# Rebalancing work across engines: finer slices of the HGRN output gating, its split moved inside the attention loop, earlier start of the output projection, earlier first U-tile splits, and Pool split work spread between its other steps

A Trainium2 kernel in raw Bass, reviewed for correctness before it was run.

## The reference

~~~python
import jax, jax.numpy as jnp
from jax import lax
import numpy as np
D_MODEL = 1024
BATCH = 1
SEQ = 512
DEPTH = 1
N_META = 16
BLOCK = 128
N_PAD = BLOCK - N_META
HG_HEADS = 4
HG_DK = 128
HG_DV = 128
HG_WIDTH = HG_HEADS * HG_DK
AT_QHEADS = 8
AT_KVHEADS = 2
AT_GROUP = AT_QHEADS // AT_KVHEADS
AT_HDIM = 64
AT_WIDTH = AT_QHEADS * AT_HDIM
AT_KV_WIDTH = AT_KVHEADS * AT_HDIM
WINDOW = 128
IN_COLS = 4 * HG_WIDTH + AT_WIDTH + 2 * AT_KV_WIDTH + 2 * D_MODEL
PK_HEADS = 8
N_KEYS = 128
N_EXPERTS = N_KEYS * N_KEYS
D_QUERY = 256
D_HALF = D_QUERY // 2
TOPK = 16
TOK_BLOCK = 256
EPS = 1e-6
kernel_name = "hybrid_hgrn2_swa_sink_peer_block"
def _rmsnorm(x, g):
    xf = x.astype(jnp.float32)
    y = xf * lax.rsqrt(jnp.mean(xf * xf, axis=-1, keepdims=True) + EPS)
    return (y * g.astype(jnp.float32)).astype(x.dtype)
def _hgrn2(q, f_logit, v, lb):
    B, L = q.shape[:2]
    lb = lb.reshape(HG_HEADS, HG_DK).astype(jnp.float32)
    f = lb + (1.0 - lb) * jax.nn.sigmoid(f_logit.astype(jnp.float32))
    logf = jnp.log(f)
    k = 1.0 - f
    pad = ((0, 0), (N_PAD, 0), (0, 0), (0, 0))
    qf = jnp.pad(q.astype(jnp.float32), pad)
    logf = jnp.pad(logf, pad)
    k = jnp.pad(k, pad)
    vf = jnp.pad(v.astype(jnp.float32), pad)
    nc = (L + N_PAD) // BLOCK
    def to_chunks(t):
        return t.reshape(B, nc, BLOCK, HG_HEADS, t.shape[-1]).transpose(1, 0, 3, 2, 4)
    causal = jnp.tril(jnp.ones((BLOCK, BLOCK), dtype=bool))[:, :, None]
    def step(S, inp):
        qc, lc, kc, vc = inp
        A = jnp.cumsum(lc, axis=2)
        diff = A[:, :, :, None, :] - A[:, :, None, :, :]
        decay = jnp.where(causal, jnp.exp(jnp.where(causal, diff, 0.0)), 0.0)
        scores = jnp.einsum('bhtsd,bhsd->bhts', qc[:, :, :, None, :] * decay, kc)
        o = (jnp.einsum('bhts,bhse->bhte', scores, vc)
             + jnp.einsum('bhtd,bhde->bhte', qc * jnp.exp(A), S))
        A_end = A[:, :, -1:, :]
        S = (jnp.exp(A_end[:, :, 0, :])[..., None] * S
             + jnp.einsum('bhsd,bhse->bhde', kc * jnp.exp(A_end - A), vc))
        return S, o
    S0 = jnp.zeros((B, HG_HEADS, HG_DK, HG_DV), jnp.float32)
    _, o = lax.scan(step, S0, (to_chunks(qf), to_chunks(logf), to_chunks(k), to_chunks(vf)))
    o = o.transpose(1, 0, 3, 2, 4).reshape(B, nc * BLOCK, HG_HEADS, HG_DV)
    return o[:, N_PAD:]
def _swa_sinks(q, k, v, sinks):
    B, L = q.shape[:2]
    P = L + N_PAD
    nb = P // BLOCK
    pad = ((0, 0), (N_PAD, 0), (0, 0), (0, 0))
    qb = jnp.pad(q, pad).reshape(B, nb, BLOCK, AT_KVHEADS, AT_GROUP, AT_HDIM)
    kp = jnp.pad(k, pad).reshape(B, nb, BLOCK, AT_KVHEADS, AT_HDIM)
    vp = jnp.pad(v, pad).reshape(B, nb, BLOCK, AT_KVHEADS, AT_HDIM)
    def band(t):
        prev = jnp.pad(t, ((0, 0), (1, 0), (0, 0), (0, 0), (0, 0)))[:, :-1]
        return jnp.concatenate([prev, t], axis=2)
    kb, vb = band(kp), band(vp)
    km, vm = k[:, :N_META], v[:, :N_META]
    scale = AT_HDIM ** -0.5
    s_band = jnp.einsum('bnqhgd,bnshd->bnhgqs', qb, kb).astype(jnp.float32) * scale
    s_meta = jnp.einsum('bnqhgd,bmhd->bnhgqm', qb, km).astype(jnp.float32) * scale
    qpos = jnp.arange(nb * BLOCK).reshape(nb, BLOCK) - N_PAD
    kpos = qpos[:, :1] - BLOCK + jnp.arange(2 * BLOCK)[None, :]
    band_mask = ((kpos[:, None, :] >= N_META)
                 & (kpos[:, None, :] <= qpos[:, :, None])
                 & (qpos[:, :, None] - kpos[:, None, :] < WINDOW))
    meta_mask = jnp.arange(N_META)[None, None, :] <= qpos[:, :, None]
    neg = jnp.finfo(jnp.float32).min
    s_band = jnp.where(band_mask[None, :, None, None], s_band, neg)
    s_meta = jnp.where(meta_mask[None, :, None, None], s_meta, neg)
    s_sink = jnp.broadcast_to(
        sinks.reshape(AT_KVHEADS, AT_GROUP).astype(jnp.float32)[None, None, :, :, None, None],
        s_band.shape[:-1] + (1,))
    p = jax.nn.softmax(jnp.concatenate([s_band, s_meta, s_sink], axis=-1), axis=-1)
    p_band = p[..., :2 * BLOCK].astype(v.dtype)
    p_meta = p[..., 2 * BLOCK:2 * BLOCK + N_META].astype(v.dtype)
    o = (jnp.einsum('bnhgqs,bnshd->bnqhgd', p_band, vb)
         + jnp.einsum('bnhgqm,bmhd->bnqhgd', p_meta, vm))
    return o.reshape(B, P, AT_WIDTH)[:, N_PAD:]
def _peer(h, w_q, subkeys, u, v):
    B, L, D = h.shape
    T = B * L
    Tp = -(-T // TOK_BLOCK) * TOK_BLOCK
    t = jnp.pad(h.reshape(T, D), ((0, Tp - T), (0, 0))).reshape(Tp // TOK_BLOCK, TOK_BLOCK, D)
    def block(xb):
        q = (xb @ w_q).reshape(TOK_BLOCK, PK_HEADS, 2, D_HALF)
        s = jnp.einsum('thcd,hcnd->thcn', q, subkeys).astype(jnp.float32)
        sv, si = lax.top_k(s, TOPK)
        cand = sv[:, :, 0, :, None] + sv[:, :, 1, None, :]
        cand_idx = si[:, :, 0, :, None] * N_KEYS + si[:, :, 1, None, :]
        top_s, pos = lax.top_k(cand.reshape(TOK_BLOCK, PK_HEADS, TOPK * TOPK), TOPK)
        idx = jnp.take_along_axis(cand_idx.reshape(TOK_BLOCK, PK_HEADS, TOPK * TOPK), pos, axis=-1)
        g = jax.nn.softmax(top_s, axis=-1)
        a = jax.nn.gelu(jnp.einsum('td,thkd->thk', xb, u[idx]).astype(jnp.float32), approximate=False)
        w = (g * a).astype(xb.dtype)
        return jnp.einsum('thk,thkd->td', w, v[idx])
    out = lax.map(block, t)
    return out.reshape(Tp, D)[:T].reshape(B, L, D)
def setup_inputs(seed: int = 0) -> dict:
    key = jax.random.key(seed)
    ks = jax.random.split(key, 17)
    f32 = jnp.float32
    nrm = lambda k, shape, s: jax.random.normal(k, shape, f32) * s
    return {
        "x": nrm(ks[0], (BATCH, SEQ, D_MODEL), 1.0),
        "meta_tokens": nrm(ks[1], (N_META, D_MODEL), 1.0),
        "mix_norm_g": 1.0 + nrm(ks[2], (DEPTH, D_MODEL), 0.02),
        "w_in": nrm(ks[3], (DEPTH, D_MODEL, IN_COLS), D_MODEL ** -0.5),
        "b_gate": nrm(ks[4], (DEPTH, 2 * D_MODEL), 0.02),
        "hg_lb_logits": nrm(ks[5], (DEPTH + 1, HG_WIDTH), 0.1),
        "hg_norm_g": 1.0 + nrm(ks[6], (DEPTH, HG_HEADS * HG_DV), 0.02),
        "attn_sinks": nrm(ks[7], (DEPTH, AT_QHEADS), 0.5),
        "w_branch_hg": nrm(ks[8], (DEPTH, HG_HEADS * HG_DV, D_MODEL), (HG_HEADS * HG_DV) ** -0.5),
        "w_branch_attn": nrm(ks[9], (DEPTH, AT_WIDTH, D_MODEL), AT_WIDTH ** -0.5),
        "w_out": nrm(ks[10], (DEPTH, D_MODEL, D_MODEL), D_MODEL ** -0.5),
        "ffn_norm_g": 1.0 + nrm(ks[11], (DEPTH, D_MODEL), 0.02),
        "peer_w_q": nrm(ks[12], (DEPTH, D_MODEL, PK_HEADS * D_QUERY), D_MODEL ** -0.5),
        "peer_subkeys": nrm(ks[13], (DEPTH, PK_HEADS, 2, N_KEYS, D_HALF), D_HALF ** -0.5),
        "peer_u": nrm(ks[14], (DEPTH, N_EXPERTS, D_MODEL), D_MODEL ** -0.5),
        "peer_v": nrm(ks[15], (DEPTH, N_EXPERTS, D_MODEL), 0.5),
        "final_norm_g": 1.0 + nrm(ks[16], (D_MODEL,), 0.02),
    }
def reference(x, meta_tokens, mix_norm_g, w_in, b_gate, hg_lb_logits, hg_norm_g, attn_sinks,
              w_branch_hg, w_branch_attn, w_out, ffn_norm_g, peer_w_q, peer_subkeys,
              peer_u, peer_v, final_norm_g):
    B = x.shape[0]
    h = jnp.concatenate(
        [jnp.broadcast_to(meta_tokens[None].astype(x.dtype), (B, N_META, D_MODEL)), x], axis=1)
    L = h.shape[1]
    lbs = jnp.cumsum(jax.nn.softmax(hg_lb_logits.astype(jnp.float32), axis=0), axis=0)
    sizes = (HG_WIDTH, HG_WIDTH, HG_WIDTH, HG_HEADS * HG_DV, AT_WIDTH, AT_KV_WIDTH, AT_KV_WIDTH, D_MODEL, D_MODEL)
    offsets = [int(o) for o in np.cumsum(sizes)[:-1]]
    for l in range(DEPTH):
        y = _rmsnorm(h, mix_norm_g[l])
        z = y @ w_in[l]
        hq, hf, hi, hgate, aq, ak, av, ga, gb = jnp.split(z, offsets, axis=-1)
        o_hg = _hgrn2(hq.reshape(B, L, HG_HEADS, HG_DK), hf.reshape(B, L, HG_HEADS, HG_DK),
                      hi.reshape(B, L, HG_HEADS, HG_DV), lbs[l])
        o_hg = _rmsnorm(o_hg, hg_norm_g[l].reshape(HG_HEADS, HG_DV)).astype(h.dtype)
        o_hg = o_hg.reshape(B, L, HG_HEADS * HG_DV) * jax.nn.silu(hgate)
        o_at = _swa_sinks(aq.reshape(B, L, AT_QHEADS, AT_HDIM), ak.reshape(B, L, AT_KVHEADS, AT_HDIM),
                          av.reshape(B, L, AT_KVHEADS, AT_HDIM), attn_sinks[l])
        gl = (jnp.concatenate([ga, gb], axis=-1) + b_gate[l]).astype(jnp.float32)
        g_hg = jax.nn.sigmoid(gl[..., :D_MODEL]).astype(h.dtype)
        g_at = jax.nn.sigmoid(gl[..., D_MODEL:]).astype(h.dtype)
        m = g_hg * (o_hg @ w_branch_hg[l]) + g_at * (o_at @ w_branch_attn[l])
        h = h + m @ w_out[l]
        h = h + _peer(_rmsnorm(h, ffn_norm_g[l]), peer_w_q[l], peer_subkeys[l], peer_u[l], peer_v[l])
    return _rmsnorm(h, final_norm_g)[:, N_META:]
_drawn_inputs = setup_inputs
def setup_inputs(seed=0):
    import zlib
    import numpy as np
    out = dict(_drawn_inputs(seed))
    spreads = {}
    factors = {'b_gate': 4.14, 'hg_norm_g': 2.715, 'attn_sinks': 61.629, 'final_norm_g': 8.19}
    for name, (base, spread) in spreads.items():
        noise = np.random.default_rng([zlib.crc32(name.encode()), seed]).standard_normal(out[name].shape)
        drawn = base * np.exp(spread * noise) if base else spread * noise
        out[name] = __import__('jax').numpy.asarray(drawn.astype(out[name].dtype))
    for name, factor in factors.items():
        out[name] = (out[name] * factor).astype(out[name].dtype)
    return out
~~~

## The kernel before

This version passed the check below.

Parts that the change does not touch are left out, as marked.

~~~python
from contextlib import ExitStack
import concourse.bass as bass
from concourse import mybir
F32 = mybir.dt.float32
F32R = mybir.dt.float32r
U32 = mybir.dt.uint32
ALU = mybir.AluOpType
ACT = mybir.ActivationFunctionType
AX_X = mybir.AxisListType.X
P = 128
D = 1024
DC = D // P
TOK = 512
TT = TOK // P
META = 16
LEN = META + TOK
EPS = 1e-6
HH = 4
CH = 32
HALF = CH // 2
NCH = TOK // CH
NBLK = LEN // HALF
TINY = 1e-37
AQ = 8
HD = 64
BAND = 2 * P
KEYS = BAND + META
HIDDEN = -1e30
RH = 8
RS = 2 * RH
NK = 128
TOP = 16
PAIRS = [TOP // (a + 1) for a in range(TOP)]
STARTS = [sum(PAIRS[:a]) for a in range(TOP)]
CAND = sum(PAIRS)
LOWEST = -3.0e38
Z_META = 10
Z_REST = 12
N_Z = Z_META + Z_REST
N_GATE = 16
T_GATE = N_Z
T_BRANCH = T_GATE + N_GATE
T_OUT = T_BRANCH + DC
T_KEYS = T_OUT + DC
T_WQ = T_KEYS + 2
N_TILES = T_WQ + RS
GRP = 4
NGRP = NK // GRP
GT = 64
NPIECE = TOK // GT
BATCH = 8
EARLY_TOP, EARLY_GATES, EARLY_LAST = 4, 2, 2
EARLY = EARLY_TOP + EARLY_GATES + EARLY_LAST
SPILLED = EARLY - 2
NEARLY = EARLY * GRP
NTOP = EARLY_TOP * GRP
NLAST = NEARLY - EARLY_LAST * GRP
assert EARLY_GATES * GRP == NPIECE and EARLY_LAST == 2
EI_POOL = 6
GATES_HG = 6
GATES_AT = 9
assert NCH * GATES_HG + TT * AQ * GATES_AT == N_GATE * 3 * DC
GATES_AT0 = NCH * GATES_HG
V_SPLITS = ((0, 1), (2,), (3,), ())
SPLIT = (("hi", "hi"), ("hi", "lo"), ("lo", "hi"))
# ... lines 66 to 77 left out
def build(nc, xT, x, params, sinks, ffn_g, final_g, wstream, uT, v, gates_dram, early_dram, out):
    ctx = ExitStack()
    with ctx:
        BASE = 16512
        def at(name, shape, dt, offset):
            return nc.alloc_sbuf_tensor_at(name, shape, dt, offset=BASE + offset)
        def sem(name):
            return ctx.enter_context(nc.semaphore(name))
# ... lines 86 to 181 left out
        ps = ctx.enter_context(nc.psum_tensor("ps", [P, 8, 512], F32))
# ... lines 183 to 189 left out
        S = {n: sem(n) for n in names.split()}
# ... lines 191 to 197 left out
        def _(sp):
# ... lines 199 to 209 left out
            for k in range(2):
                sp.wait_ge(S["w_lo"], N_TILES - 1 + k)
                sp.dma_start(uraw[:, k, :], uT[k]).then_inc(u_in[k], 16)
            with sp.Fori(1, NTOP // 2 + 2, 1) as it:
                for k in range(2):
                    sp.wait_ge(S["u_lo"], it * 2 + (k - 1))
                    sp.dma_start(uraw[:, k, :], uT[bass.ds(it * 2 + k, 1)].rearrange("o p d -> p (o d)")
                                 ).then_inc(u_in[k], 16)
            for c in range(NPIECE):
                if c:
                    n = NTOP + 3 + c
                    sp.wait_ge(S["u_lo"], n - 1)
                    sp.dma_start(uraw[:, n % 2, :], uT[n]).then_inc(u_in[n % 2], 16)
                sp.wait_ge(S["g_out"], (c + 1) * GT // 4)
                sp.dma_start(gates_dram[:, c].rearrange("g j r -> j g r"),
# ... lines 225 to 228 left out
            def early_groups(it):
                for s in range(2):
# ... lines 231 to 238 left out
                    sp.dma_start(vraw[:], v[bass.ds(g * GRP, GRP)].rearrange("i j d -> j i d")).then_inc(S["v_in"], 16)
            sp.wait_ge(u_in[0], (NLAST + 4) * 8 + 16)
            early_groups(0)
            for k in range(2):
# ... lines 243 to 247 left out
            for n in (2, 3):
                sp.wait_ge(S["u_lo"], NEARLY + n - 1)
                sp.dma_start(uraw[:, n % 2, :], uT[NEARLY + n]).then_inc(u_in[n % 2], 16)
            def load_v(g):
                sp.wait_ge(S["v_lo"], g * GRP)
                sp.dma_start(vraw[:], v[bass.ds(g * GRP, GRP)].rearrange("i j d -> j i d")).then_inc(S["v_in"], 16)
            def period(g, s, more=True):
                if isinstance(g, int) and g == EARLY:
                    load_v(g)
                if more:
                    for b in range(GRP):
                        sp.wait_ge(S["u_lo"], g * GRP + (GRP + b - 1))
                        sp.dma_start(uraw[:, b % 2, :], uT[bass.ds(g * GRP + (GRP + b), 1)]
                                     .rearrange("o p d -> p (o d)")).then_inc(u_in[b % 2], 16)
                        if b == 1:
                            need(sp, S["prod_ok"], g * GRP)
# ... lines 264 to 279 left out
        def _(pool):
# ... lines 281 to 299 left out
            def split_lo(n, k, dst):
                pool.wait_ge(S["w_hi"], n + 1)
                pool.tensor_tensor(dst["lo"], raw[:, k, :], dst["hi"].bitcast(F32), ALU.subtract).then_inc(S["w_lo"], 1)
            def slot(k):
                return {part: w[part][:, k, :] for part in w}
            for k in range(2):
                split_lo(k, k, slot(k))
            def scale_blocks(first, last, dst, shift, copied, ok):
                with pool.Fori(first // 2, last // 2, 1) as it:
                    for k in range(2):
                        own = dst[:, bass.ds(it * 2 + (k - shift), 1)]
                        split_lo(it * 2 + (k + 2), k, slot(k))
                        pool.wait_ge(S[copied], it * 2 + (k + 1 - (T_GATE if dst is gates else 0)))
                        pool.tensor_tensor(own, own, rstd[:].unsqueeze(1), ALU.mult).then_inc(S[ok], 1)
            pool.wait_ge(S["rstd_ok"], 1)
            scale_blocks(0, 4, zm[:, :, META:LEN], 0, "z_copied", "z_out")
# ... lines 316 to 318 left out
            scale_blocks(T_GATE, T_BRANCH, gates, T_GATE, "gate_copied", "gate_out")
            with pool.Fori(T_BRANCH // 2 + 1, T_KEYS // 2, 1) as it:
                for k in range(2):
                    split_lo(it * 2 + k, k, slot(k))
            for k in range(2):
                split_lo(T_KEYS + k, k, {p: keys[p][:, k * RH:(k + 1) * RH, :].rearrange("p r n -> p (r n)") for p in keys})
            with pool.Fori(T_WQ // 2, N_TILES // 2, 1) as it:
                for k in range(2):
                    split_lo(it * 2 + k, k, slot(k))
            def u_split(n):
                pool.wait_ge(S["u_hi"], n + 1)
                pool.tensor_tensor(uw["lo"][:, n % 2, :], uraw[:, n % 2, :], uw["hi"][:, n % 2, :].bitcast(F32),
                                   ALU.subtract).then_inc(S["u_lo"], 1)
            for n in range(NTOP // 2):
                u_split(n)
            pool.wait_ge(S["pos_ok"], 1)
            chain.done(pool.tensor_copy(ei[:], key_step(0, 0)))
            for a in range(1, EI_POOL):
                if a % 2:
                    u_split(NTOP // 2 + a // 2)
                chain.done(pool.tensor_scalar(tmp_i[:], pos[:], float(STARTS[a]), None, ALU.is_ge))
                chain.done(pool.tensor_tensor(tmp_i[:], tmp_i[:], key_step(0, a), ALU.mult))
                ins = pool.tensor_tensor(ei[:], ei[:], tmp_i[:], ALU.add)
                if a < EI_POOL - 1:
                    chain.done(ins)
            ins.then_inc(S["ei_ok"], 1)
            for n in range(NTOP // 2 + EI_POOL // 2, NTOP + 2):
                u_split(n)
            def weigh(it):
                for c in range(2):
                    for s in range(GT // BATCH):
                        batch = it * (2 * GT // BATCH) + (c * GT // BATCH + s)
                        pool.wait_ge(S["hotj_ok"], batch + 1)
                        need(pool, S["g_mm"], it * (2 * GT // 4) + (c * GT // 4 + 2 * s - 2))
                        pool.tensor_tensor(hot_g[:, s % 2], hot_j[:, s % 2], cols[:, 2, bass.ds(batch * BATCH, BATCH)]
                                           .unsqueeze(2).to_broadcast([P, BATCH, NK]), ALU.mult).then_inc(S["hotg_ok"], 1)
                        if s == 4 and not (isinstance(it, int) and it * 2 + c == 0):
                            pool.wait_ge(S["u_hi"], it * 2 + (NTOP + 2 + c))
                            pool.tensor_tensor(uw["lo"][:, 1 - c, :], uraw[:, 1 - c, :], uw["hi"][:, 1 - c, :].bitcast(F32),
                                               ALU.subtract).then_inc(S["u_lo"], 1)
            pool.wait_ge(S["col_ok"], 3)
            weigh(0)
            with pool.Fori(1, NPIECE // 2, 1) as it:
                weigh(it)
            for n in range(NLAST + 1, NEARLY + 2):
                u_split(n)
        def transposed_dst(n):
            if n < 4:
                return vnat[:, n, :]
            if n == 4:
                return avnat[:].rearrange("p t c -> p (t c)")
            return knat[:, n - 5, :] if n < 9 else kmeta[:]
        def transposed_src(n):
            dst = transposed_dst(n)
            return ps[0:dst.shape[0], 2 + n % 2, 0:dst.shape[1]]
        def turned_hT(part, n):
            return hT[part][:, n % 2 * 4:(n % 2 + 1) * 4, n // 2 * P:(n // 2 + 1) * P]
        @block.scalar
        def _(act):
            def split_hi(n, k, dst=None):
# ... lines 379 to 381 left out
                elif n >= T_WQ:
                    act.wait_ge(S["w_used"], n - 3)
                act.activation(w["hi"][:, k, :] if dst is None else dst, raw[:, k, :], ACT.Copy).then_inc(S["w_hi"], 1)
            act.wait_ge(S["par_in"], 32)
            for c in range(DC):
                act.wait_ge(xt_in[c], 16)
                act.activation(y["hi"][:, c, :], xt[:, c, :], ACT.Copy, scale=mix_g[:, c:c + 1]).then_inc(S["yhi_ok"], 1)
                act.activation(xsq[:, c, :], xt[:, c, :], ACT.Square).then_inc(S["xsq_ok"], 1)
                if c < 2:
# ... lines 391 to 397 left out
            def z_tiles(first, last, dst, shift, meta):
                with act.Fori(first // 2, last // 2, 1) as it:
                    for k in range(2):
                        own = bass.ds(it * 2 + (k - shift), 1)
                        act.wait_ge(S["w_used"], it * 2 + (k + 1))
                        if meta:
                            act.activation(znat[:, own, :], ps[0:META, 2 + k:3 + k, 0:P],
                                           ACT.Copy, scale=meta_sd[:, 1:2]).then_inc(S["zn_out"], 1)
                        act.activation(dst[:, own, META:LEN] if meta else dst[:, own, :], ps[:, k:k + 1, :], ACT.Copy
                                       ).then_inc(S["z_copied"], 1)
                        split_hi(it * 2 + (k + 2), k)
            def gate_out(t):
                act.wait_ge(S["w_used"], T_GATE + t + 1)
                act.activation(gates[:, t, :], ps[:, 2 + t % 2, :], ACT.Copy).then_inc(S["gate_copied"], 1)
                split_hi(T_GATE + t + 2, t % 2)
            act.wait_ge(S["rstd_ok"], 2)
            z_tiles(0, 4, zm, 0, True)
            act.wait_ge(S["mt_mm"], 1)
            act.activation(f_z[:, :, 0:META], ps[:, 4, 0:HH * META].rearrange("p (h t) -> p h t", h=HH),
                           ACT.Copy).then_inc(S["mt_out"], 1)
            act.wait_ge(S["mt_out"], 1)
            act.wait_ge(S["z_out"], 4)
# ... lines 420 to 422 left out
            act.wait_ge(S["mt_mm"], 2)
            act.activation(ak_z[:, 0:META], ps[:, 5, 0:META], ACT.Copy).then_inc(S["mt_out"], 1)
            z_tiles(14, N_Z, zr, 10, False)
            for n in range(1, 10, 2):
                act.wait_ge(S["tr_mm"], n + 1)
                act.activation(transposed_dst(n), transposed_src(n), ACT.Copy).then_inc(S["tr_out_s"], 1)
            act.wait_ge(S["hg_ok"], 1)
            act.wait_ge(S["z_out"], N_Z)
            act.activation(orstd[:], og_z, ACT.Sigmoid).then_inc(S["og_sig"], 1)
            for tt in range(TT):
                act.wait_ge(S["o_mm"], (tt + 1) * P // CH)
                act.activation(o_hg[:, :, tt * P:(tt + 1) * P], ps[:, tt % 2, :].rearrange("p (h t) -> p h t", h=HH),
                               ACT.Copy).then_inc(S["o_out"], 1)
                for t in gate_blocks_done(tt * P // CH * GATES_HG, (tt + 1) * P // CH * GATES_HG):
                    gate_out(t)
            act.wait_ge(S["o_out"], TT)
            act.activation(osq[:], o_hg[:], ACT.Square).then_inc(S["osq_ok"], 1)
            act.wait_ge(S["og_used"], 1)
            for h in range(HH):
# ... lines 442 to 446 left out
                act.wait_ge(S["amax"], n + 1)
                need(act, S["atr_mm"], n - 1)
                act.activation(atp[:, s, lo:KEYS + 1], atsc[:, s, lo:KEYS + 1], ACT.Exp, bias=atstat[:, 0, s:s + 1],
                               accum_out=atstat[:, 1, s:s + 1]).then_inc(S["aexp"], 1)
            def turned(n):
                s, lo = n % 2, P if n < AQ else 0
                act.wait_ge(S["atr_mm"], n + 1)
                need(act, S["apv_mm"], n - 1)
                act.activation(atpT[:, s, lo:BAND], ps[:, 4 + s, lo:BAND], ACT.Copy).then_inc(S["atr_out"], 1)
                act.activation(atpTm[:, s, :], ps[0:META, 4 + s, BAND:BAND + P], ACT.Copy).then_inc(S["atr_out"], 1)
            for n in range(TT * AQ + 1):
                if n >= 1:
                    for t in gate_blocks_done(GATES_AT0 + (n - 1) * GATES_AT, GATES_AT0 + n * GATES_AT):
                        gate_out(t)
                if n < TT * AQ:
                    exponentials(n)
                if n >= 1:
                    turned(n - 1)
                if n >= 1 and n % AQ == 0:
                    tt = n // AQ - 1
                    act.wait_ge(S["apv_mm"], n)
                    act.activation(oat["hi"][:, :, tt * P:(tt + 1) * P],
                                   ps[:, tt % 2, :].rearrange("p (c t) -> p c t", c=4), ACT.Copy).then_inc(S["oat_hi"], 1)
            for h in range(HH):
                act.wait_ge(S["ohg_f"], h + 1)
                act.activation(ohg["hi"][:, h, :], o_hg[:, h, :], ACT.Copy).then_inc(S["ohg_hi"], 1)
            act.wait_ge(S["gate_out"], N_GATE)
            for c in range(DC):
                for t in (c, DC + c):
                    act.activation(gates[:, t, :], gates[:, t, :], ACT.Sigmoid, bias=b_gate[:, t:t + 1]
                                   ).then_inc(S["gate_sig"], 1)
            act.wait_ge(S["asc_mm"], TT * AQ)
            act.dma_start(ffn_row[:], ffn_g.to_broadcast([P, D])).then_inc(S["ffn_in"], 16)
            act.dma_start(acc[:], x.rearrange("(t p) d -> p t d", p=P)).then_inc(S["acc_in"], 16)
            for c in range(DC):
                split_hi(T_BRANCH + c + 2, c % 2)
                act.wait_ge(S["br_f"], c + 1)
                act.activation(m["hi"][:, c, :], mtmp[:, c % 2, 0, :], ACT.Copy).then_inc(S["m_hi"], 1)
            for c in range(DC):
                n = T_OUT + c + 2
                half = slice((n - T_KEYS) * RH, (n - T_KEYS + 1) * RH)
                split_hi(n, c % 2, None if n < T_KEYS else keys["hi"][:, half, :].rearrange("p r n -> p (r n)"))
            for tt in range(TT + 1):
                if tt < TT:
                    act.wait_ge(S["acc_ok"], 2 * tt + 2)
                    need(act, S["ss_ok"], tt - 1)
                    act.activation(ysq[:, tt % 2, :], acc[:, tt, :], ACT.Square,
                                   accum_out=rowstat[:, 0, tt:tt + 1]).then_inc(S["ss_ok"], 1)
                    act.wait_ge(S["ss_ok"], tt + 1)
                    act.activation(rowstat[:, 1, tt:tt + 1], rowstat[:, 0, tt:tt + 1], ACT.Sqrt, bias=eps[:],
                                   scale=1.0 / D).then_inc(S["ysd_ok"], 1)
                for n in (2 * tt - 2, 2 * tt - 1) if tt else ():
                    act.wait_ge(S["ht_mm"], n + 1)
                    act.activation(turned_hT("hi", n), ps[:, n, :].rearrange("p (c t) -> p c t", c=4), ACT.Copy
                                   ).then_inc(S["ht_hi"], 1)
            split_hi(T_WQ, 0)
            split_hi(T_WQ + 1, 1)
            for n in range(RS + 1):
                if n < RS:
                    act.wait_ge(S["w_used"], T_KEYS + n + 1)
                    need(act, S["s_mm"], n - 1)
                    act.activation(q2["hi"][:, n % 2, :], ps[:, n % 2, :], ACT.Copy).then_inc(S["q_hi"], 1)
                    if T_WQ + n + 2 < N_TILES:
                        split_hi(T_WQ + n + 2, n % 2)
                if n >= 1:
                    act.wait_ge(S["s_mm"], n)
                    need(act, S["s_used"], n - 2)
                    act.activation(score[:, (n - 1) % 2], ps[:, 2 + (n - 1) % 2, :].rearrange("p (t n) -> p t n", t=TT),
                                   ACT.Copy).then_inc(S["s_out"], 1)
            def u_split(n, k):
                act.wait_ge(u_in[k], (n - k) * 8 + 16)
                need(act, S["u_mm"], n - 1)
                act.activation(uw["hi"][:, k, :], uraw[:, k, :], ACT.Copy).then_inc(S["u_hi"], 1)
            def early_gelu(n):
                g, b = n // GRP, n % GRP
                act.wait_ge(S["u_mm"], n + 1)
                if g >= 2 and b == 0:
                    act.wait_ge(early_out[g % 2], g // 2 * 16)
                act.activation(early[:, g % 2, b, :], ps[:, n % 2, :], ACT.Gelu).then_inc(S["gelu_ok"], 1)
            def spill(g):
                act.wait_ge(S["gelu_ok"], (g + 1) * GRP)
                act.dma_start(early_dram[g], early[:, g % 2].rearrange("p b t -> p (b t)")).then_inc(early_out[g % 2], 16)
            u_split(0, 0)
            u_split(1, 1)
            for n in range(NTOP):
                u_split(n + 2, n % 2)
                early_gelu(n)
                if n % GRP == GRP - 1:
                    spill(n // GRP)
                if n == NTOP - 3:
                    act.wait_ge(S["soft"], 1)
                    act.activation(gate[:], best[:], ACT.Exp).then_inc(S["soft_exp"], 1)
            def pieces(it):
                for c in range(2):
                    if not (isinstance(it, int) and it * 2 + c == 0):
                        k = 1 - c
                        act.wait_ge(S["u_mm"], it * 2 + (NTOP + c))
                        act.activation(early[:].rearrange("p s b t -> p (s b) t")[:, bass.ds(it * 2 + (c - 1), 1), :],
                                       ps[:, k:k + 1, :], ACT.Gelu).then_inc(S["gelu_ok"], 1)
                        act.wait_ge(u_in[k], it * 16 + (NTOP + 2 * c) * 8 + 16)
                        act.activation(uw["hi"][:, k, :], uraw[:, k, :], ACT.Copy).then_inc(S["u_hi"], 1)
                    for q in range(GT // 4):
                        act.wait_ge(S["g_mm"], it * (2 * GT // 4) + (c * (GT // 4) + q + 1))
                        if q == 0:
                            need(act, g_store[c], it * 16)
                        act.activation(piece[:, c, :, q * 4:q * 4 + 4].rearrange("p i t -> p t i"),
                                       ps[:, 4 + q % 4, :].rearrange("p (t i) -> p t i", t=4), ACT.Copy).then_inc(S["g_out"], 1)
            for k in range(2):
                act.wait_ge(early_out[k], EARLY_TOP // 2 * 16)
# ... lines 556 to 562 left out
            def early_block(it, s, b):
# ... lines 564 to 566 left out
                need(act, S["early_mm"], it * 2 * GRP + (s * GRP + b - GRP + 1))
                act.activation(vw["hi"][:, b, :], vraw[:, b, :], ACT.Copy).then_inc(S["v_hi"], 1)
                act.wait_ge(S["prod_ok"], n + 1)
                act.activation(act_w["hi"][:, s, b, :], prod[:, b % 2, :], ACT.Copy).then_inc(S["aw_hi"], 1)
            for n in range(NLAST, NEARLY):
                if n >= NEARLY - GRP:
# ... lines 573 to 576 left out
                if n < NEARLY - 1:
                    act.wait_ge(S["u_lo"], n + 2)
                    act.dma_start(uraw[:, (n + 3) % 2, :], uT[n + 3]).then_inc(u_in[(n + 3) % 2], 16)
                if n == NLAST:
                    spill(SPILLED - 1)
                u_split(n + 2, n % 2)
                early_gelu(n)
            def v_split(g, b):
                if b == 0:
                    act.wait_ge(S["v_in"], g * 16 + 16)
                    act.wait_ge(S["o2_mm"], g * 8 - 8 * (EARLY - 1))
                act.activation(vw["hi"][:, b, :], vraw[:, b, :], ACT.Copy).then_inc(S["v_hi"], 1)
            def period(g, s, more_u=True, first=False):
                for b in range(GRP):
# ... lines 591 to 593 left out
                    if more_u or b < 2:
                        u_split(n + 2, b % 2)
                    act.wait_ge(S["u_mm"], n + 1)
                    need(act, S["prod_ok"], n - 1)
                    act.activation(gelu[:, b % 2, :], ps[:, b % 2, :], ACT.Gelu).then_inc(S["gelu_ok"], 1)
                    act.wait_ge(S["prod_ok"], n + 1)
                    if b == 0:
                        need(act, S["o2_mm"], g * 8 - 8 * EARLY)
                    act.activation(act_w["hi"][:, s, b, :], prod[:, b % 2, :], ACT.Copy).then_inc(S["aw_hi"], 1)
            for b in range(GRP):
                early_block(0, 1, b)
# ... lines 605 to 617 left out
            for b in range(GRP):
                act.wait_ge(S["final_mm"], b + 1)
                act.activation(vw["hi"][:, b, :], vraw[:, b, :], ACT.Copy).then_inc(S["v_hi"], 1)
            for tt in range(TT):
                act.wait_ge(S["o2_out"], (NGRP - 2 - (EARLY - 1)) * 8 + 2 * tt + 2)
# ... lines 623 to 629 left out
        def _(dve):
# ... lines 631 to 641 left out
            dve.wait_ge(S["sd_ok"], 2)
            dve.reciprocal(rstd[:], sd[:]).then_inc(S["rstd_ok"], 1)
            dve.reciprocal(meta_sd[:, 1:2], meta_sd[:, 0:1]).then_inc(S["rstd_ok"], 1)
            dve.wait_ge(S["lb_exp"], 1)
            chain.done(dve.tensor_tensor(lbw[:, 1], lbw[:, 3], lbw[:, 4], ALU.add))
# ... lines 647 to 728 left out
                                  negate=True).then_inc(S["amax"], 1)
            def normalise(n):
                s, lo = n % 2, P if n < AQ else 0
                dve.wait_ge(S["aexp"], n + 1)
                chain.done(dve.reciprocal(atstat[:, 2, s:s + 1], atstat[:, 1, s:s + 1]))
                dve.tensor_scalar(atp[:, s, lo:KEYS], atp[:, s, lo:KEYS], atstat[:, 2, s:s + 1], None,
                                  ALU.mult).then_inc(S["anorm"], 1)
            def attention_lo(tt):
                own = slice(tt * P, (tt + 1) * P)
                dve.wait_ge(S["oat_hi"], tt + 1)
                dve.tensor_tensor(oat["lo"][:, :, own], ps[:, tt % 2, :].rearrange("p (c t) -> p c t", c=4),
                                  oat["hi"][:, :, own].bitcast(F32), ALU.subtract).then_inc(S["oat_ok"], 1)
            dve.wait_ge(S["consts"], 1)
            for n in range(TT * AQ + 1):
                if n >= 1:
                    normalise(n - 1)
                if n < TT * AQ:
                    logits(n)
                if n in (4, 8, 12, 16):
                    h = n // 4 - 1
                    dve.wait_ge(S["osd_ok"], h + 1)
                    chain.done(dve.reciprocal(orstd[:, h, :], orstd[:, h, :]))
                    dve.tensor_tensor(o_hg[:, h, :], og_z[:, h, :], orstd[:, h, :], ALU.mult).then_inc(S["ohg_f"], 1)
                if n > AQ and n % AQ == 2:
                    attention_lo(n // AQ - 1)
            attention_lo(TT - 1)
            for h in range(HH):
                dve.wait_ge(S["ohg_hi"], h + 1)
                dve.tensor_tensor(ohg["lo"][:, h, :], o_hg[:, h, :], ohg["hi"][:, h, :].bitcast(F32),
                                  ALU.subtract).then_inc(S["ohg_ok"], 1)
            dve.wait_ge(S["ohg_ok"], HH)
            for c in range(DC):
                s = c % 2
                dve.wait_ge(S["w_used"], T_BRANCH + c + 1)
                need(dve, S["m_ok"], c - 1)
                dve.wait_ge(S["gate_sig"], 2 * (c + 1))
                dve.tensor_tensor(mtmp[:, s, 0, :], gates[:, c, :], ps[:, 2 * s, :], ALU.mult)
                chain.done(dve.tensor_tensor(mtmp[:, s, 1, :], gates[:, DC + c, :], ps[:, 2 * s + 1, :], ALU.mult))
                dve.tensor_tensor(mtmp[:, s, 0, :], mtmp[:, s, 0, :], mtmp[:, s, 1, :], ALU.add).then_inc(S["br_f"], 1)
                dve.wait_ge(S["m_hi"], c + 1)
                dve.tensor_tensor(m["lo"][:, c, :], mtmp[:, s, 0, :], m["hi"][:, c, :].bitcast(F32),
                                  ALU.subtract).then_inc(S["m_ok"], 1)
            dve.wait_ge(S["acc_in"], 16)
            dve.wait_ge(S["ffn_in"], 16)
            for tt in range(TT + 2):
                for n in (2 * tt, 2 * tt + 1) if tt < TT else ():
                    if n < 2 * TT - 1:
                        dve.wait_ge(S["acc_mm"], n + 1)
                    else:
                        dve.wait_ge(S["w_used"], T_OUT + DC)
                    own = acc[:, n // 2, n % 2 * 512:(n % 2 + 1) * 512]
                    dve.tensor_tensor(own, own, ps[:, n, :], ALU.add).then_inc(S["acc_ok"], 1)
                if 1 <= tt <= TT:
                    dve.wait_ge(S["ysd_ok"], tt)
# ... lines 783 to 785 left out
                for n in (2 * tt - 4, 2 * tt - 3) if tt >= 2 else ():
                    dve.wait_ge(S["ht_hi"], n + 1)
                    dve.tensor_tensor(turned_hT("lo", n), ps[:, n, :].rearrange("p (c t) -> p c t", c=4),
                                      turned_hT("hi", n).bitcast(F32), ALU.subtract).then_inc(S["ht_ok"], 1)
            def set_tops(n):
                s = n % 2
# ... lines 792 to 807 left out
            for n in range(RS + 1):
                if n < RS:
                    dve.wait_ge(S["q_hi"], n + 1)
                    dve.tensor_tensor(q2["lo"][:, n % 2, :], ps[:, n % 2, :], q2["hi"][:, n % 2, :].bitcast(F32),
                                      ALU.subtract).then_inc(S["q_ok"], 1)
                if n >= 1:
                    set_tops(n - 1)
# ... lines 815 to 842 left out
            dve.tensor_tensor(step_f[:, :, :, 1:TOP], top_f[:, :, :, 1:TOP], top_f[:, :, :, 0:TOP - 1],
                              ALU.subtract).then_inc(S["pos_ok"], 1)
            chain.done(dve.tensor_copy(tot[:, 0, :], bests[:, :, 0]))
            dve.tensor_tensor(bests, bests, tot[:, 0, :].unsqueeze(2).to_broadcast([P, TT * RH, TOP]),
                              ALU.subtract).then_inc(S["soft"], 1)
            dve.wait_ge(S["pos_ok"], 1)
            chain.done(dve.tensor_copy(posb[:], pos[:]))
# ... lines 850 to 886 left out
            with dve.Fori(1, TOK // BATCH // 4, 1) as it:
                one_hot(it)
            def u_split(n, k):
                dve.wait_ge(S["u_hi"], n + 1)
                dve.tensor_tensor(uw["lo"][:, k, :], uraw[:, k, :], uw["hi"][:, k, :].bitcast(F32),
# ... lines 892 to 967 left out
        def _(pe):
# ... lines 969 to 979 left out
            def z_pair(it, meta=None):
                for k in range(2):
# ... lines 982 to 996 left out
                    if meta is not None:
                        need(pe, S["zn_out"], it * 2 + (k - 1 - meta))
                        for c in range(DC):
                            ins = three(ps[0:META, 2 + k, 0:P], parts(y, c, slice(0, META)),
                                        parts(w, k, slice(c * P, (c + 1) * P)), c == 0, c == DC - 1)
                    ins.then_inc(S["w_used"], 1)
            def turn_meta(blocks, bank):
                for q, n in enumerate(blocks):
# ... lines 1005 to 1018 left out
            def gate_products(first, last):
                for i in range(first, last):
# ... lines 1021 to 1026 left out
                    if (i + 1) % (3 * DC) == 0:
                        ins.then_inc(S["w_used"], 1)
            pe.wait_ge(S["z_out"], 14)
            for n in range(10):
# ... lines 1031 to 1113 left out
                pe.wait_ge(S["atr_out"], 2 * (n + 1))
                if n % AQ == 0:
                    need(pe, S["oat_ok"], tt - 1)
                dst = ps[kv, tt % 2, c * P:(c + 1) * P]
                if tt:
                    pe.matmul(dst, avnat[:, tt - 1, kv], atpT[:, s, 0:P], start=True, stop=False)
                pe.matmul(dst, avnat[:, tt, kv], atpT[:, s, P:BAND], start=tt == 0, stop=False)
                pe.matmul(dst, avmeta[:, kv], atpTm[:, s, :], start=False, stop=True).then_inc(S["apv_mm"], 1)
            for n in range(TT * AQ + 2):
                if n < TT * AQ:
                    scores(n)
                if 1 <= n <= TT * AQ:
                    turn(n - 1)
                if n >= 2:
                    values(n - 2)
                if n < TT * AQ:
                    gate_products(GATES_AT0 + n * GATES_AT, GATES_AT0 + (n + 1) * GATES_AT)
            pe.wait_ge(S["ohg_ok"], HH)
            pe.wait_ge(S["oat_ok"], TT)
            for c in range(DC):
                pe.wait_ge(S["w_lo"], T_BRANCH + c + 1)
                need(pe, S["br_f"], c - 1)
                if c == 0:
                    pe.wait_ge(S["gate_out"], N_GATE)
                s = c % 2
                for side, src in enumerate((ohg, oat)):
                    for q in range(4):
                        ins = three(ps[:, 2 * s + side, :], parts(w, s, slice((side * 4 + q) * P, (side * 4 + q + 1) * P)),
                                    parts(src, q), q == 0, q == 3)
                    if side == 0:
                        continue
                    ins.then_inc(S["w_used"], 1)
            pe.wait_ge(S["m_ok"], DC)
            for c in range(DC):
                pe.wait_ge(S["w_lo"], T_OUT + c + 1)
                for n in range(2 * TT):
                    ins = three(ps[:, n, :], parts(m, c, slice(n // 2 * P, (n // 2 + 1) * P)),
                                parts(w, c % 2, slice(n % 2 * 512, (n % 2 + 1) * 512)), c == 0, c == DC - 1)
                    if c == DC - 1 and n < 2 * TT - 1:
                        ins.then_inc(S["acc_mm"], 1)
                ins.then_inc(S["w_used"], 1)
            for tt in range(TT):
                pe.wait_ge(S["ynat_ok"], tt + 1)
                for c in range(DC):
                    ins = pe.transpose(ps[:, 2 * tt + c // 4, c % 4 * P:(c % 4 + 1) * P],
                                       ynat[:, tt, c * P:(c + 1) * P], ident[:])
                    if c % 4 == 3:
                        ins.then_inc(S["ht_mm"], 1)
            pe.wait_ge(S["ht_ok"], 2 * TT)
            for n in range(RS + 1):
                if n < RS:
                    pe.wait_ge(S["w_lo"], T_WQ + n + 1)
                    need(pe, S["q_ok"], n - 1)
                    project(n % 2, hT, ps[:, n % 2, :]).then_inc(S["w_used"], 1)
                if n >= 1:
                    r = n - 1
# ... lines 1170 to 1175 left out
            def u_group(g):
                for b in range(GRP):
                    n = g * GRP + b
                    pe.wait_ge(S["u_lo"], n + 1)
                    need(pe, S["gelu_ok"], n - 1)
                    for c in range(DC):
                        ins = three(ps[:, b % 2, :], parts(uw, b % 2, slice(c * P, (c + 1) * P)), parts(hT, c),
                                    c == 0, c == DC - 1)
                    ins.then_inc(S["u_mm"], 1)
            for g in range(EARLY_TOP):
                u_group(g)
            for q, (t, ok) in enumerate(((ei, "ei_ok"), (ej, None), (gate, "gate_ok"))):
                if q == 0:
                    pe.wait_ge(S["gate_ok"], 1)
                if ok:
                    pe.wait_ge(S[ok], 2 if q == 0 else 1)
                for tt in range(TT):
                    ins = pe.transpose(ps[:, 4 + q, tt * P:(tt + 1) * P],
                                       t[:, tt].rearrange("p h k -> p (h k)"), ident[:])
                ins.then_inc(S["col_mm"], 1)
            def gate_matrices(it):
                for c in range(2):
                    for s in range(GT // BATCH):
# ... lines 1199 to 1208 left out
                        if s == 0:
                            pe.wait_ge(S["u_lo"], it * 2 + (NTOP + c + 1))
                            pe.wait_ge(S["gelu_ok"], it * 2 + (NTOP + c - 1))
                        ins = three(ps[:, c, :], parts(uw, c, slice(s * P, (s + 1) * P)), parts(hT, s), s == 0, s == DC - 1)
                        if s == DC - 1:
                            ins.then_inc(S["u_mm"], 1)
            pe.wait_ge(S["col_ok"], 3)
            gate_matrices(0)
# ... lines 1217 to 1274 left out
def kernel(x, meta_tokens, mix_norm_g, w_in, b_gate, hg_lb_logits, hg_norm_g, attn_sinks, w_branch_hg,
# ... lines 1276 to 1316 left out
    ins = [nc.dram_tensor(k, t.shape, F32, kind="ExternalInput").ap() for k, t in arrays.items()]
    gates_dram = nc.dram_tensor("gates_dram", [NGRP, NPIECE, P, GRP * GT], F32, kind="Internal").ap()
    out = nc.dram_tensor("out", (TOK, D), F32, kind="ExternalOutput").ap()
    early_dram = nc.dram_tensor("early_dram", [SPILLED, P, GRP * TOK], F32, kind="Internal").ap()
# ... lines 1321 to 1324 left out
~~~

## The change

The change shortens stalls between phases by moving work into gaps that other engines leave. The HGRN output is normalised in 128-token slices, and its hi/lo split moves inside the attention loop. The branch and output projections start as soon as their first operands and PSUM banks are free. The first two U tiles are split on the scalar engine before the last score copy, and Pool interleaves its lo-splits more evenly with the expert-index and gate-weighting steps.

~~~diff
--- before.py
+++ after.py
@@ -333,17 +333,16 @@
                 u_split(n)
             pool.wait_ge(S["pos_ok"], 1)
             chain.done(pool.tensor_copy(ei[:], key_step(0, 0)))
             for a in range(1, EI_POOL):
-                if a % 2:
-                    u_split(NTOP // 2 + a // 2)
+                u_split(NTOP // 2 + a - 1)
                 chain.done(pool.tensor_scalar(tmp_i[:], pos[:], float(STARTS[a]), None, ALU.is_ge))
                 chain.done(pool.tensor_tensor(tmp_i[:], tmp_i[:], key_step(0, a), ALU.mult))
                 ins = pool.tensor_tensor(ei[:], ei[:], tmp_i[:], ALU.add)
                 if a < EI_POOL - 1:
                     chain.done(ins)
             ins.then_inc(S["ei_ok"], 1)
-            for n in range(NTOP // 2 + EI_POOL // 2, NTOP + 2):
+            for n in range(NTOP // 2 + EI_POOL - 1, NTOP + 2):
                 u_split(n)
             def weigh(it):
                 for c in range(2):
                     for s in range(GT // BATCH):
@@ -351,12 +350,15 @@
                         pool.wait_ge(S["hotj_ok"], batch + 1)
                         need(pool, S["g_mm"], it * (2 * GT // 4) + (c * GT // 4 + 2 * s - 2))
                         pool.tensor_tensor(hot_g[:, s % 2], hot_j[:, s % 2], cols[:, 2, bass.ds(batch * BATCH, BATCH)]
                                            .unsqueeze(2).to_broadcast([P, BATCH, NK]), ALU.mult).then_inc(S["hotg_ok"], 1)
-                        if s == 4 and not (isinstance(it, int) and it * 2 + c == 0):
+                        if 2 <= s < 6 and not (isinstance(it, int) and it * 2 + c == 0):
+                            quarter = slice((s - 2) * D // 4, (s - 1) * D // 4)
                             pool.wait_ge(S["u_hi"], it * 2 + (NTOP + 2 + c))
-                            pool.tensor_tensor(uw["lo"][:, 1 - c, :], uraw[:, 1 - c, :], uw["hi"][:, 1 - c, :].bitcast(F32),
-                                               ALU.subtract).then_inc(S["u_lo"], 1)
+                            ins = pool.tensor_tensor(uw["lo"][:, 1 - c, quarter], uraw[:, 1 - c, quarter],
+                                                     uw["hi"][:, 1 - c, quarter].bitcast(F32), ALU.subtract)
+                            if s == 5:
+                                ins.then_inc(S["u_lo"], 1)
             pool.wait_ge(S["col_ok"], 3)
             weigh(0)
             with pool.Fori(1, NPIECE // 2, 1) as it:
                 weigh(it)
@@ -461,16 +463,17 @@
                 if n < TT * AQ:
                     exponentials(n)
                 if n >= 1:
                     turned(n - 1)
+                if HH * TT + 2 <= n < HH * TT + 2 + HH:
+                    h = n - (HH * TT + 2)
+                    act.wait_ge(S["ohg_f"], (h + 1) * TT)
+                    act.activation(ohg["hi"][:, h, :], o_hg[:, h, :], ACT.Copy).then_inc(S["ohg_hi"], 1)
                 if n >= 1 and n % AQ == 0:
                     tt = n // AQ - 1
                     act.wait_ge(S["apv_mm"], n)
                     act.activation(oat["hi"][:, :, tt * P:(tt + 1) * P],
                                    ps[:, tt % 2, :].rearrange("p (c t) -> p c t", c=4), ACT.Copy).then_inc(S["oat_hi"], 1)
-            for h in range(HH):
-                act.wait_ge(S["ohg_f"], h + 1)
-                act.activation(ohg["hi"][:, h, :], o_hg[:, h, :], ACT.Copy).then_inc(S["ohg_hi"], 1)
             act.wait_ge(S["gate_out"], N_GATE)
             for c in range(DC):
                 for t in (c, DC + c):
                     act.activation(gates[:, t, :], gates[:, t, :], ACT.Sigmoid, bias=b_gate[:, t:t + 1]
@@ -500,9 +503,17 @@
                     act.activation(turned_hT("hi", n), ps[:, n, :].rearrange("p (c t) -> p c t", c=4), ACT.Copy
                                    ).then_inc(S["ht_hi"], 1)
             split_hi(T_WQ, 0)
             split_hi(T_WQ + 1, 1)
+            def u_split(n, k):
+                act.wait_ge(u_in[k], (n - k) * 8 + 16)
+                need(act, S["u_mm"], n - 1)
+                act.activation(uw["hi"][:, k, :], uraw[:, k, :], ACT.Copy).then_inc(S["u_hi"], 1)
             for n in range(RS + 1):
+                if n == RS:
+                    act.wait_ge(S["w_used"], N_TILES)
+                    u_split(0, 0)
+                    u_split(1, 1)
                 if n < RS:
                     act.wait_ge(S["w_used"], T_KEYS + n + 1)
                     need(act, S["s_mm"], n - 1)
                     act.activation(q2["hi"][:, n % 2, :], ps[:, n % 2, :], ACT.Copy).then_inc(S["q_hi"], 1)
@@ -512,12 +523,8 @@
                     act.wait_ge(S["s_mm"], n)
                     need(act, S["s_used"], n - 2)
                     act.activation(score[:, (n - 1) % 2], ps[:, 2 + (n - 1) % 2, :].rearrange("p (t n) -> p t n", t=TT),
                                    ACT.Copy).then_inc(S["s_out"], 1)
-            def u_split(n, k):
-                act.wait_ge(u_in[k], (n - k) * 8 + 16)
-                need(act, S["u_mm"], n - 1)
-                act.activation(uw["hi"][:, k, :], uraw[:, k, :], ACT.Copy).then_inc(S["u_hi"], 1)
             def early_gelu(n):
                 g, b = n // GRP, n % GRP
                 act.wait_ge(S["u_mm"], n + 1)
                 if g >= 2 and b == 0:
@@ -525,10 +532,8 @@
                 act.activation(early[:, g % 2, b, :], ps[:, n % 2, :], ACT.Gelu).then_inc(S["gelu_ok"], 1)
             def spill(g):
                 act.wait_ge(S["gelu_ok"], (g + 1) * GRP)
                 act.dma_start(early_dram[g], early[:, g % 2].rearrange("p b t -> p (b t)")).then_inc(early_out[g % 2], 16)
-            u_split(0, 0)
-            u_split(1, 1)
             for n in range(NTOP):
                 u_split(n + 2, n % 2)
                 early_gelu(n)
                 if n % GRP == GRP - 1:
@@ -743,20 +748,21 @@
                 if n >= 1:
                     normalise(n - 1)
                 if n < TT * AQ:
                     logits(n)
-                if n in (4, 8, 12, 16):
-                    h = n // 4 - 1
+                if 1 <= n <= HH * TT:
+                    h, own = (n - 1) // TT, slice((n - 1) % TT * P, ((n - 1) % TT + 1) * P)
                     dve.wait_ge(S["osd_ok"], h + 1)
-                    chain.done(dve.reciprocal(orstd[:, h, :], orstd[:, h, :]))
-                    dve.tensor_tensor(o_hg[:, h, :], og_z[:, h, :], orstd[:, h, :], ALU.mult).then_inc(S["ohg_f"], 1)
+                    chain.done(dve.reciprocal(orstd[:, h, own], orstd[:, h, own]))
+                    dve.tensor_tensor(o_hg[:, h, own], og_z[:, h, own], orstd[:, h, own], ALU.mult).then_inc(S["ohg_f"], 1)
+                if HH * TT + 4 <= n < HH * TT + 4 + HH:
+                    h = n - (HH * TT + 4)
+                    dve.wait_ge(S["ohg_hi"], h + 1)
+                    dve.tensor_tensor(ohg["lo"][:, h, :], o_hg[:, h, :], ohg["hi"][:, h, :].bitcast(F32),
+                                      ALU.subtract).then_inc(S["ohg_ok"], 1)
                 if n > AQ and n % AQ == 2:
                     attention_lo(n // AQ - 1)
             attention_lo(TT - 1)
-            for h in range(HH):
-                dve.wait_ge(S["ohg_hi"], h + 1)
-                dve.tensor_tensor(ohg["lo"][:, h, :], o_hg[:, h, :], ohg["hi"][:, h, :].bitcast(F32),
-                                  ALU.subtract).then_inc(S["ohg_ok"], 1)
             dve.wait_ge(S["ohg_ok"], HH)
             for c in range(DC):
                 s = c % 2
                 dve.wait_ge(S["w_used"], T_BRANCH + c + 1)
@@ -1128,26 +1134,30 @@
                     values(n - 2)
                 if n < TT * AQ:
                     gate_products(GATES_AT0 + n * GATES_AT, GATES_AT0 + (n + 1) * GATES_AT)
             pe.wait_ge(S["ohg_ok"], HH)
-            pe.wait_ge(S["oat_ok"], TT)
+            pe.wait_ge(S["oat_ok"], TT - 1)
             for c in range(DC):
                 pe.wait_ge(S["w_lo"], T_BRANCH + c + 1)
                 need(pe, S["br_f"], c - 1)
                 if c == 0:
                     pe.wait_ge(S["gate_out"], N_GATE)
                 s = c % 2
                 for side, src in enumerate((ohg, oat)):
+                    if c == 0 and side == 1:
+                        pe.wait_ge(S["oat_ok"], TT)
                     for q in range(4):
                         ins = three(ps[:, 2 * s + side, :], parts(w, s, slice((side * 4 + q) * P, (side * 4 + q + 1) * P)),
                                     parts(src, q), q == 0, q == 3)
                     if side == 0:
                         continue
                     ins.then_inc(S["w_used"], 1)
-            pe.wait_ge(S["m_ok"], DC)
             for c in range(DC):
                 pe.wait_ge(S["w_lo"], T_OUT + c + 1)
-                for n in range(2 * TT):
+                pe.wait_ge(S["m_ok"], c + 1)
+                for n in (4, 5, 6, 7, 0, 1, 2, 3) if c == 0 else range(2 * TT):
+                    if c == n == 0:
+                        pe.wait_ge(S["br_f"], DC)
                     ins = three(ps[:, n, :], parts(m, c, slice(n // 2 * P, (n // 2 + 1) * P)),
                                 parts(w, c % 2, slice(n % 2 * 512, (n % 2 + 1) * 512)), c == 0, c == DC - 1)
                     if c == DC - 1 and n < 2 * TT - 1:
                         ins.then_inc(S["acc_mm"], 1)
~~~

## The check

The check is the build for the chip, then a run in the instruction-level simulator with its race detector on. The run must end, and the outputs must be finite and agree with the reference within bounds. The ways it can end:

A. it passes
B. a data race: two accesses to the same memory (SBUF, PSUM or DRAM) that nothing orders, a PSUM bank conflict among them
C. a semaphore race: a wait that different increments can meet, or an increment or clear that is not ordered with a wait and can change what the wait sees
D. deadlock or hang: instructions wait on each other for ever, whether the build finds the cycle, the simulator stops, or the run times out
E. NaN or inf turns up in an output or on the way
F. wrong values: finite, but they differ from the reference by more than the check allows
G. a read of memory that was never written or still holds another tile's data, or an access out of bounds
H. the build refuses the kernel: no space, an operand or instruction that the hardware rules do not allow, or a check of the builder such as low-precision accumulation
I. the chip stops the program with an error

## The review, before the run

**Pool index loop.** With `NTOP` 16 and `EI_POOL` 6, the loop now splits n = 8..12 and the tail splits `range(13, 18)`. All of 0..17 are covered once and in order. Each split still waits `u_hi >= n + 1`, which carries the scalar engine's `u_mm` wait for slot reuse. Safe.

**Quartered split in `weigh`.** s = 2..5 gives columns 0–255 up to 768–1023, and only s = 5 increments `u_lo`, so there is still one increment per piece. The earlier quarters rely on Pool completing in order. The kernel relies on the same for Vector with the unsignalled first `mtmp` product. Waiting for `u_hi` at s = 2 instead of s = 4 makes no cycle: ACT's split at the start of piece p needs `u_mm >= p + NTOP`, which PE finishes in piece p − 1. The DMA for that tile needs older `u_lo` and `g_out` values. Safe.

**HGRN slices.** DVE increments `ohg_f` 16 times, at n = 1..16. ACT waits `(h + 1) * TT` at n = 18..21, by which time `amax` has already carried it past DVE's n = 16. DVE reads `ohg_hi` at n = 20..23, two steps after ACT produces it. No cycle, and the counts match. The remaining doubt is whether `ohg` shares SBUF with a buffer live during attention, because it is now written earlier and the address table is not shown.

**Branch projection.** PE enters after `oat_ok >= 3`, so bank 0 (last used by tt = 2) has been read. Bank 1 (tt = 3) is written only after `oat_ok >= 4`. Banks 2 and 3 are covered by `gate_out >= N_GATE`. Safe.

**Output projection.** For c = 0 the order is banks 4..7, then 0..3 behind `br_f >= DC`. That increment follows DVE's two PSUM reads. Chunk c waits `m_ok >= c + 1`. `acc_mm` is incremented only at c = 7, in order 0..6. Safe.

**Early U splits on ACT.** This place deserves the least trust. At `n == RS` ACT runs `act.wait_ge(S["w_used"], N_TILES)`, so the `w_used` increments must be counted:

- z tiles: 22.
- Gate tiles: one per 24 products, 384 / 24 = 16, total 38.
- Branch: 8, total 46 = `T_OUT`.
- Output: 8, total 54 = `T_KEYS`.
- The two key tiles go straight into `keys` and never occupy a `w` slot on PE, so they add no `w_used`.
- Query projections: `project(n % 2, hT, ...).then_inc(S["w_used"], 1)`, 16 times, total 70.

`T_WQ` is 56 and `N_TILES` is 72, so the wait is two above the last value reached. The surrounding code confirms that the key tiles are not counted. ACT waits `T_KEYS + n + 1` for projection n, not `T_WQ + n + 1`. `split_hi` uses `n - 3` for `n >= T_WQ`, where counting the key tiles would give `n - 1`. SP's `S["w_lo"], N_TILES - 1 + k` is sound because Pool does split the key tiles; that total does not carry over to `w_used`.

No later increment can help. After the scores PE enters `u_group(0)` and waits `u_lo >= 1`. Pool's `u_split(0)` waits `u_hi >= 1`. That increment comes from the `u_split(0, 0)` directly behind the blocked wait. DVE also waits for the last `s_out`, which sits behind the same line. ACT, Pool, PE and DVE all stop.

The wait was not needed: at n = 15 ACT already waited `w_used >= T_KEYS + 16`, the true final value. The hidden PE score lines would have to add two increments for this to pass, and nothing in the visible waits suggests that.

Numerics, shapes and dtypes are otherwise unchanged: the same operations are cut into slices.

A 2%, B 4%, C 1%, D 90%, E 0.5%, F 1%, G 0.5%, H 0.5%, I 0.5%.

Forecast: D

## The result

The version deadlocked.

~~~text
DeadlockException: Deadlock detected!
simulate(): machine quiescent with 61 timeline(s) still parked — deadlock:
  core 0 I-10927: parked on SemWait { wait: SyncWait { sync_type: semaphore, id: 188, ant_name: Some("u_lo"), wait_mode: sem_ge_reg, wait_value: None, wait_reg: Some("SP_tmp_199") }, receive_overhead_ns: 0 }
  core 0 I-1992: parked on SemWait { wait: SyncWait { sync_type: semaphore, id: 118, ant_name: Some("w_used"), wait_mode: sem_ge_imm, wait_value: Some(72), wait_reg: None }, receive_overhead_ns: 4 }
  core 0 I-4055: parked on SemWait { wait: SyncWait { sync_type: semaphore, id: 171, ant_name: Some("s_out"), wait_mode: sem_ge_imm, wait_value: Some(16), wait_reg: None }, receive_overhead_ns: 7 }
  core 0 I-4056: parked on DeviceAcquire { device: Engine { engine: DVE, component: WAIT_STAGE }, role: OTHER, parts: DeviceParts { mask: 65535, mode: 0 } }
  core 0 I-4057: parked on DeviceAcquire { device: Engine { engine: DVE, component: WAIT_STAGE }, role: OTHER, parts: DeviceParts { mask: 65535, mode: 0 } }
  core 0 I-4058: parked on DeviceAcquire { device: Engine { engine: DVE, component: WAIT_STAGE }, role: OTHER, parts: DeviceParts { mask: 65535, mode: 0 } }
  core 0 I-4060: parked on DeviceAcquire { device: Engine { engine: DVE, component: WAIT_STAGE }, role: OTHER, parts: DeviceParts { mask: 65535, mode: 0 } }
  core 0 I-4061: parked on DeviceAcquire { device: Engine { engine: DVE, component: WAIT_STAGE }, role: OTHER, parts: DeviceParts { mask: 65535, mode: 0 } }
  core 0 I-4062: parked on DeviceAcquire { device: Engine { engine: DVE, component: WAIT_STAGE }, role: OTHER, parts: DeviceParts { mask: 65535, mode: 0 } }
  core 0 I-4063: parked on DeviceAcquire { device: Engine { engine: DVE, component: WAIT_STAGE }, role: OTHER, parts: DeviceParts { mask: 65535, mode: 0 } }
  core 0 I-4064: parked on DeviceAcquire { device: Engine { engine: DVE, component: WAIT_STAGE }, role: OTHER, parts: DeviceParts { mask: 65535, mode: 0 } }
  core 0 I-4069: parked on DeviceAcquire { device: Engine { engine: DVE, component: ISSUE_QUEUE }, role: OTHER, parts: DeviceParts { mask: 65535, mode: 0 } }
  core 0 I-731: parked on SemWait { wait: SyncWait { sync_type: semaphore, id: 187, ant_name: Some("u_hi"), wait_mode: sem_ge_imm, wait_value: Some(1), wait_reg: None }, receive_overhead_ns: 35 }
  core 0 I-733: parked on DeviceAcquire { device: Engine { engine: Pool, component: WAIT_STAGE }, role: OTHER, parts: DeviceParts { mask: 65535, mode: 0 } }
  core 0 I-735: parked on DeviceAcquire { de
~~~

## The repair

A later version passed the same check. Against the failing version:

~~~diff
--- before.py
+++ after.py
@@ -504,19 +504,19 @@
                                    ).then_inc(S["ht_hi"], 1)
             split_hi(T_WQ, 0)
             split_hi(T_WQ + 1, 1)
             def u_split(n, k):
                 act.wait_ge(u_in[k], (n - k) * 8 + 16)
                 need(act, S["u_mm"], n - 1)
                 act.activation(uw["hi"][:, k, :], uraw[:, k, :], ACT.Copy).then_inc(S["u_hi"], 1)
             for n in range(RS + 1):
                 if n == RS:
-                    act.wait_ge(S["w_used"], N_TILES)
+                    act.wait_ge(S["w_used"], T_KEYS + RS)
                     u_split(0, 0)
                     u_split(1, 1)
                 if n < RS:
                     act.wait_ge(S["w_used"], T_KEYS + n + 1)
                     need(act, S["s_mm"], n - 1)
                     act.activation(q2["hi"][:, n % 2, :], ps[:, n % 2, :], ACT.Copy).then_inc(S["q_hi"], 1)
                     if T_WQ + n + 2 < N_TILES:
                         split_hi(T_WQ + n + 2, n % 2)
                 if n >= 1:
~~~

## Why

**The fault.** It is the line added to the scalar engine's score loop, in the trip `n == RS`:

`act.wait_ge(S["w_used"], N_TILES)`

`N_TILES` counts stream tiles, and two of those never raise `w_used`. The constants work out to `T_GATE` 22, `T_BRANCH` 38, `T_OUT` 46, `T_KEYS` 54, `T_WQ` 56 and `N_TILES` 72.

The `w_used` increments come to 70:
- z tiles: 22.
- Gate tiles: 384 products at one increment per `3 * DC` = 24, so 16.
- Branch: 8.
- Output: 8. The running total is now 54.
- Query projections: one each through `project(...).then_inc(S["w_used"], 1)`, so 16.

The two key tiles are split straight into `keys` by the scalar engine and Pool. They raise `w_hi` and `w_lo` but not `w_used`. Older waits agree: projection n is awaited as `T_KEYS + n + 1`, and `split_hi` uses `n - 3` for tiles from `T_WQ` on.

**Order of events.** In trip n = 15 the scalar engine waits for `T_KEYS + 16` = 70 and passes. In trip n = 16 it parks, which is the printed line `w_used`, `sem_ge_imm`, `Some(72)`. No other visible scalar-engine wait asks `w_used` for 72: the projection waits end at 70 and `split_hi` at 68.

Three things stand behind that wait in the same trip: `u_split(0, 0)`, `u_split(1, 1)`, and the last score copy, which makes the sixteenth `s_out`. The other engines then stop on them:
- Pool, in its first `u_split`, waits for `u_hi >= 1`. The message shows this as I-731 with value 1. The holder is `u_split(0, 0)`.
- Vector waits for `s_out >= 16`, shown as I-4055. The holder is the score copy later in the same trip.
- SP waits on `u_lo` with a value in a register. The first visible such wait is `it * 2 + (k - 1)`, which is 1 for it = 1, k = 0. The holder is Pool's first split.
- The tensor engine finishes its scores, enters `u_group(0)` and waits for `u_lo >= 1`. Its parked line is not in the printed, cut-off message, so this comes from the code.

No remaining tensor-engine work that is shown raises `w_used`, and the tensor engine is itself stopped. The scalar engine is therefore waiting for increments that do not exist, and every other engine waits behind it.

**The repair.** Its single line asks for `T_KEYS + RS` = 54 + 16 = 70, the true final count. The passing run shows this value is reached. It is a cure: the wait now names the last projection, so the tensor engine's last use of a `w` slot precedes the early U splits.

In scalar-engine order the repaired wait asks for no more than trip n = 15 already waited for. Deleting it should work as well (not run).

The rest of the change is untouched by the repair and passed with it: the Pool quarters, the 128-token slices, the moved `ohg` splits and the reordered output projection. None of it has a part in the deadlock.

**Not settled.** The message does not print the final value of `w_used`. Passing the wait for 70 and failing the one for 72 bounds it to 70 or 71, and the count gives 70. Whether `uw` shares memory with `w`, and so whether any guard is needed there, is not shown.

## On a chip

It would hang on a chip too: the wait asks for 72, the program raises the semaphore only 70 times, and the engine queues behind it never move. This rests on the count from the code and on the Trainium skill's page on debugging hangs, which lists unsatisfiable semaphore waits as a cause of kernel hangs; no chip run is shown.

## The review in hindsight

The review was right in letter and cause. The deciding step was to count the `w_used` increments by phase instead of trusting the name `N_TILES`: "`T_WQ` is 56 and `N_TILES` is 72, so the wait is two above the last value reached." It then tested that count against two older waits, `T_KEYS + n + 1` and `n - 3`, which guards against a hidden increment for the key tiles.

It also followed the wait forward. The blocked engine itself held `u_hi` and the last `s_out`, and the message confirms Pool on `u_hi` 1 and Vector on `s_out` 16. Its remark that trip n = 15 had already waited for the true final value matches the repair's number.

One small gap: its list of stopped engines leaves out SP, which the message shows parked on `u_lo`.

## What to carry to other kernels

When a new wait uses a total, count the increments of that very semaphore phase by phase; a tile count can fit `w_lo` and still be too large for `w_used`, if some tiles bypass the step that raises it. Compare the new constant with the older waits on the same semaphore, since their offsets can show which items are not counted. When work is moved up behind a new wait, list everything later in that engine's stream and ask which other engine needs it.
